# A change to a kernel

A Trainium2 kernel in Tile for eight cores. Each change is traced through the code before it is run; then its result is given, and at the end why.

## The inputs

From the reference program:

~~~python
D_MODEL = 2048
BATCH = 1
SEQ = 256
DEPTH = 1
HEAD_DIM = 128
A_HEADS = 8
DIL_PATTERNS = ((128, 1), (512, 4), (2048, 16))
B_Q_HEADS = 8
B_KV_HEADS = 2
GRID_W = 64
ROPE_THETA = 10000.0
Q_BLOCK = 128
NORM_EPS = 1e-6
PEER_HEADS = 8
PEER_N_KEYS = 128
PEER_N_EXPERTS = PEER_N_KEYS * PEER_N_KEYS
PEER_QUERY_DIM = 256
PEER_TOPK = 16
TOKEN_BLOCK = 128
A_WIDTH = A_HEADS * HEAD_DIM
B_Q_WIDTH = B_Q_HEADS * HEAD_DIM
B_KV_WIDTH = B_KV_HEADS * HEAD_DIM
MIX_WIDTH = A_WIDTH + B_Q_WIDTH
IN_COLS = 3 * A_WIDTH + B_Q_WIDTH + 2 * B_KV_WIDTH
kernel_name = "hybrid_dilated_gqa_peer_encoder"
_drawn_inputs = setup_float32
def setup_float32(seed: int = 0) -> dict:
    key = jax.random.key(0)
    ks = jax.random.split(key, 12)
    f32 = jnp.float32
    x = jax.random.normal(ks[0], (BATCH, SEQ, D_MODEL), f32)
    norm1_g = 1.0 + 0.02 * jax.random.normal(ks[1], (DEPTH, D_MODEL), f32)
    w_in = jax.random.normal(ks[2], (DEPTH, D_MODEL, IN_COLS), f32) * D_MODEL ** -0.5
    q_norm_g = 1.0 + 0.02 * jax.random.normal(ks[3], (DEPTH, HEAD_DIM), f32)
    k_norm_g = 1.0 + 0.02 * jax.random.normal(ks[4], (DEPTH, HEAD_DIM), f32)
    w_out = jax.random.normal(ks[5], (DEPTH, MIX_WIDTH, D_MODEL), f32) * MIX_WIDTH ** -0.5
    norm2_g = 1.0 + 0.02 * jax.random.normal(ks[6], (DEPTH, D_MODEL), f32)
    peer_w_query = jax.random.normal(ks[7], (DEPTH, D_MODEL, PEER_HEADS * PEER_QUERY_DIM), f32) * D_MODEL ** -0.5
    peer_sub_keys = jax.random.normal(ks[8], (DEPTH, PEER_HEADS, 2, PEER_N_KEYS, PEER_QUERY_DIM // 2), f32) * (PEER_QUERY_DIM // 2) ** -0.5
    peer_u = jax.random.normal(ks[9], (DEPTH, PEER_N_EXPERTS, D_MODEL), f32) * D_MODEL ** -0.5
    peer_v = jax.random.normal(ks[10], (DEPTH, PEER_N_EXPERTS, D_MODEL), f32) * PEER_HEADS ** -0.5
    final_norm_g = 1.0 + 0.02 * jax.random.normal(ks[11], (D_MODEL,), f32)
    return {"x": x, "norm1_g": norm1_g, "w_in": w_in, "q_norm_g": q_norm_g,
            "k_norm_g": k_norm_g, "w_out": w_out, "norm2_g": norm2_g,
            "peer_w_query": peer_w_query, "peer_sub_keys": peer_sub_keys,
            "peer_u": peer_u, "peer_v": peer_v, "final_norm_g": final_norm_g}
def setup_float32(seed=0):
    import zlib
    import numpy as np
    out = dict(_drawn_inputs(seed))
    spreads = {}
    factors = {'norm1_g': 3.409,
     'q_norm_g': 7.441,
     'k_norm_g': 8.0,
     'final_norm_g': 8.462,
     'norm2_g': 7.006}
    for name, (base, spread) in spreads.items():
        noise = np.random.default_rng([zlib.crc32(name.encode()), seed]).standard_normal(out[name].shape)
        drawn = base * np.exp(spread * noise) if base else spread * noise
        out[name] = __import__('jax').numpy.asarray(drawn.astype(out[name].dtype))
    for name, factor in factors.items():
        out[name] = (out[name] * factor).astype(out[name].dtype)
    return out
def setup_inputs():
    return {k: jnp.asarray(v).astype(jnp.bfloat16) for k, v in setup_float32(0).items()}
~~~

## The kernel

This version passes the check below. Parts that the changes do not touch are left out, as marked.

~~~python
import math
import ml_dtypes
import numpy as np
import concourse.bass as bass
from concourse import mybir
BF = mybir.dt.bfloat16
F32 = mybir.dt.float32
I32 = mybir.dt.int32
U32 = mybir.dt.uint32
FR = mybir.dt.float32r
A = mybir.AluOpType
AF = mybir.ActivationFunctionType
AX = mybir.AxisListType
G = [list(range(8))]
KB = 1024
EPS = 1e-6
SC = 128 ** -0.5
def input_shard_spec():
    return {
        "peer_u": (None, ("core_a", "core_b", "hbm"), None),
        "peer_v": (None, ("core_a", "core_b", "hbm"), None),
    }
def _consts():
    i = np.arange(128)
    ident = np.eye(128)
    iota = np.tile(i[None, :], (128, 1))
    mask = (i[:, None] // 8 == i[None, :] // 8).astype(np.float32)
    sel = [(i[None, :] == 2 * i[:, None] + j - 128 * h).astype(np.float32) for h in range(2) for j in range(2)]
    cb = np.concatenate([ident, iota, mask] + sel, axis=1).astype(ml_dtypes.bfloat16)
# ... lines 30 to 44 left out
    codes = []
# ... lines 46 to 48 left out
    codes = np.tile(np.array(codes, dtype=np.int32)[None, :], (128, 1))
    return cb, rope, np.ascontiguousarray(bias), np.ascontiguousarray(codes)
SEG = ((0, 1, 16), (1, 2, 8), (2, 4, 5), (4, 8, 3), (8, 16, 1))
MAN = {mybir.EngineType.PE, mybir.EngineType.DVE, mybir.EngineType.Activation}
NC = sum((b - a) * n for a, b, n in SEG)
def exchange(tc, out, in_, stream=None, **kw):
    with tc.collective(replica_groups=G, shared_outs=[out], sems=1, stream=stream) as cc:
        (r,) = cc.sems
        n = cc.remote_dma_broadcast_einops(out, in_, remote_sem=r, **kw)
        cc.wait_inc(r, n, acquire=[out])
def kernel(tc, ins, outs):
    nc = tc.nc
    out = outs[0]
    pid = nc.partition_id()
# ... lines 63 to 66 left out
    codes_d = nc.inline_tensor(codes_np, name="c_codes")
    with tc.sbuf_pool(name="big", bufs=1) as big, tc.sbuf_pool(name="sm", bufs=1) as sm, tc.psum_pool(name="ps", bufs=8) as pp:
        def ps(shape=(128, 512), dt=F32):
            return pp.tile(list(shape), dt, name="ps", tag="ps")
        def at(kb, shape, dt, name):
            return big.tile(list(shape), dt, name=name, offset=int(kb * KB))
        def st(shape, dt, name):
            return sm.tile(list(shape), dt, name=name)
        UT = [at(4 * i, [128, 8, 128, 2], BF, f"ut{i}") for i in range(16)]
        xt = [at(128 + 4 * t, [128, 2048], BF, f"x{t}") for t in range(2)]
        xhi = at(136, [128, 16, 256], BF, "xhi")
# ... lines 78 to 82 left out
        wva = at(46, [128, 16, 128], BF, "wva")
# ... lines 84 to 92 left out
        bias = at(26, [128, 2, 2, 256], BF, "bias")
        skn = at(25, [128, 2, 128], BF, "skn")
        wo = at(152, [128, 2, 8, 256], BF, "wo")
        wq = at(160, [128, 8, 2, 256], BF, "wq")
        x1t = [at(168 + 4 * t, [128, 8, 2, 128], BF, f"x1t{t}") for t in range(2)]
        cb = st([128, 7, 128], BF, "cb")
        g1n = st([16, 128], BF, "g1n")
        g2c = st([128, 2], BF, "g2c")
        def dep(x, y, sync=True):
            c = mybir.DependencyClass.Sync if sync else mybir.DependencyClass.NoSync
            tc.add_manual_dep(x.ins, y.ins.name, mybir.DependencyInfo(c, mybir.DependencyReason.DATA), reason="order")
        cbv = cb_d[:].rearrange("p (a b) -> p a b", a=7)
        nc.scalar.dma_start(out=cb[:, 0:1], in_=cbv[:, 0:1])
        nc.scalar.dma_start(out=g1n[:], in_=ins["norm1_g"][0].rearrange("(k p) -> k p", p=128))
        wi = ins["w_in"][0].rearrange("(k p) c -> p k c", p=128)
        kvc = 4096 + (pid // 4) * 128 + ((pid % 4) // 2) * 256 + (pid % 2) * 64
        for h in range(2):
            for t in range(2):
# ... lines 111 to 113 left out
        def load_w(w, c0):
            for h in range(4):
                nc.sync.dma_start(out=w[:, 4 * h:4 * h + 4], in_=wi[:, 4 * h:4 * h + 4, bass.ds(pid * 128 + c0, 128)])
# ... lines 117 to 123 left out
        def load_late(g1_, g2_):
            def go(d, g):
                dep(d, g)
            for h in range(4):
                go(nc.sync.dma_start(out=wva[:, 4 * h:4 * h + 4], in_=wi[:, 4 * h:4 * h + 4, bass.ds(pid * 128 + 2048, 128)]), g1_)
            go(nc.sync.dma_start(out=bias[:], in_=bias_d[bass.ds(pid, 1)].rearrange("a p (h b c) -> (a p) h b c", h=2, b=2)), g1_)
            wov = ins["w_out"][0].rearrange("(a R p) c -> p a R c", a=2, R=8)
            for a in (0, 1):
                for h in range(2):
                    go(nc.sync.dma_start(out=wo[:, a, 4 * h:4 * h + 4], in_=wov[:, a, 4 * h:4 * h + 4, bass.ds(pid * 256, 256)]), g1_)
        def load_late2():
            wqv = ins["peer_w_query"][0].rearrange("(R q i j) c -> R q i j c", R=8, q=8, i=16)
            for q in range(8):
                (nc.sync.dma_start(out=wq[:, q], in_=wqv[:, q, :, :, bass.ds(pid * 256, 256)]))
            (nc.sync.dma_start(out=skn[:], in_=ins["peer_sub_keys"][0, bass.ds(pid, 1)].rearrange("a c n d -> n (a c) d")))
            (nc.sync.dma_start(out=cb[:, 1:7], in_=cbv[:, 1:7]))
        def load_u(i, gate=None):
            u = at(64 + 4 * i, [128, 4, 512], BF, f"u{i}")
            ul = ins["peer_u"][0, 128 * i:128 * i + 128].rearrange("(c el) (a f) -> el a c f", el=32, a=4)
            for a in range(4):
                d = nc.sync.dma_start(out=u[32 * a:32 * a + 32], in_=ul[:, a])
                if gate is not None:
                    dep(d, gate)
            return u
        def trans_u(i, u):
            uu = u[:].rearrange("p c f -> p (c f)").bitcast(U32).rearrange("p (c b q i) -> p q c b i", c=4, b=2, q=8)
            nc.vector.transpose(out=UT[i][:].rearrange("p q e j -> p (q e j)").bitcast(U32).rearrange("p (q c e) -> p q c e", q=8, c=4), in_=uu)
        us = []
        idb = cb[:, 0]
# ... lines 153 to 164 left out
        nc.gpsimd.memset(wzs[:], 0.0)
        def warm(n, src=None):
            p = ps()
            for _ in range(n):
                if src is None:
                    nc.tensor.matmul(p[:], lhsT=wz[:, 0:128], rhs=wz[:], start=True, stop=True)
                else:
                    nc.tensor.matmul(p[:, 0:256], lhsT=wzs[:], rhs=src, start=True, stop=True)
        def rstd_of(ms, name, w=2, eps=True):
            if eps:
                m = st([ms.shape[0], w], F32, name + "m")
                nc.gpsimd.tensor_scalar(out=m[:], in0=ms, scalar1=EPS, scalar2=None, op0=A.add)
                ms = m[:]
            r = st([ms.shape[0], w], F32, name)
            nc.gpsimd.tensor_tensor(out=r[:], in0=ms, in1=nhalf[0:ms.shape[0], 0:w], op=A.pow)
            return r
        def diag(col, name):
            dg = at(24, [128, 2, 128], F32, name + "d") if name == "r1b" else st([128, 2, 128], F32, name + "d")
            for t in range(2):
                nc.vector.tensor_scalar(out=dg[:, t], in0=idf[:], scalar1=col[:, t:t + 1], scalar2=None, op0=A.mult)
            return dg
        def rowcast(col, name, dg):
            p = ps()
            nc.tensor.matmul(p[:, 0:256], lhsT=ones[:], rhs=dg[:].rearrange("p t n -> p (t n)"), start=True, stop=True)
            r = at(42, [128, 256], F32, name) if name == "r1b" else st([128, 256], F32, name)
            nc.scalar.copy(out=r[:], in_=p[:, 0:256])
            return r
# ... lines 192 to 199 left out
        def pt_hi(p, w, n, k):
            for t in range(2):
                nc.tensor.matmul(p[t], lhsT=xhi[:, k, 128 * t:128 * t + 128], rhs=w[:, k], start=k == 0 and t == 0, stop=False, skip_group_check=True)
        def pt_lo(p, w, n, k):
            for t in range(2):
                nc.tensor.matmul(p[t], lhsT=xlo[:, k, 128 * t:128 * t + 128], rhs=w[:, k], start=False, stop=k == 15, skip_group_check=True)
# ... lines 206 to 251 left out
        g2f = st([128, 2], F32, "g2f")
        nc.gpsimd.tensor_copy(out=g2f[:], in_=g2c[:])
        def hd_pass(p, w, x, first, last, k0=0, k1=16):
            for k in range(k0, k1):
                nc.tensor.matmul(p[:, 0:256], lhsT=w[:, k], rhs=x[:, k], start=first and k == 0, stop=last and k == 15)
# ... lines 257 to 272 left out
        def rope_tr(i, ropd):
            p = ps()
            for t in range(2):
                nc.tensor.transpose(p[:, 128 * t:128 * t + 128], ropd[:, t], idf[:])
            qt = at(22 + i, [128, 256], FR, f"bT{i}")
            nc.scalar.copy(out=qt[:], in_=p[:, 0:256])
            qkT[i] = qt
# ... lines 280 to 285 left out
        va = st([128, 2, 128], BF, "va")
        with tc.manual_schedule(engines=MAN):
# ... lines 288 to 297 left out
            for t in range(2):
                nc.vector.tensor_scalar(out=qkB[:, 1, t].rearrange("p (s f) -> p s f", s=2), in0=kvr[:, bass.ds(b4, 2), t], scalar1=r1[:, t:t + 1], scalar2=None, op0=A.mult)
            rdk = rope_norm(1, tk)
            hd_pass(pqa, wqa, xhi, True, False, 0, 8)
            rope_tr(0, rdq)
            for t in range(2):
                nc.scalar.activation(out=vb[:, t].rearrange("p (s f) -> p s f", s=2), in_=kvr[:, bass.ds(b4 + 2, 2), t], func=AF.Copy, scale=r1[:, t:t + 1])
            hd_pass(pqa, wqa, xhi, True, False, 8, 16)
            sA = [ps(), ps()]
            sB = [ps(), ps()]
            hd_pass(pqa, wqa, xlo, False, True, 0, 4)
            rope_tr(1, rdk)
            hd_pass(pqa, wqa, xlo, False, True, 4, 10)
            for t in range(2):
                nc.tensor.matmul(sB[t][:, 0:256], lhsT=qkT[0][:, 128 * t:128 * t + 128], rhs=qkT[1][:], start=True, stop=True)
            hd_pass(pqa, wqa, xlo, False, True, 10, 16)
            for t in range(2):
                for h in range(2):
                    nc.tensor.matmul(sA[t][:, 0:256], lhsT=idb, rhs=bias[:, h, t], start=h == 0, stop=False)
            pva = [ps(), ps()]
            def va_pass(t, k0, k1):
                for k in range(k0, k1):
                    nc.tensor.matmul(pva[t][:, 0:128], lhsT=xhi[:, k, 128 * t:128 * t + 128], rhs=wva[:, k], start=k == 0, stop=k == 15)
            mx = st([128, 2, 2], F32, "mx")
            smx = st([128, 2, 2], F32, "smx")
            rc = st([128, 2, 2], F32, "rc")
            pe = [[at(58 + a + 0.5 * t, [128, 256], BF, f"pe{a}{t}") for t in range(2)] for a in range(2)]
            def soft1(a, sc_):
                for t in range(2):
                    nc.vector.tensor_reduce(out=mx[:, a, t:t + 1], in_=sc_[t][:, 0:256], axis=AX.X, op=A.max, negate=True)
                for t in range(2):
                    nc.scalar.activation(out=pe[a][t][:], in_=sc_[t][:, 0:256], func=AF.Exp, bias=mx[:, a, t:t + 1], scale=1.0, accum_out=smx[:, a, t:t + 1])
            def soft2(a):
                for t in range(2):
                    nc.vector.reciprocal(out=rc[:, a, t:t + 1], in_=smx[:, a, t:t + 1])
                    nc.vector.tensor_scalar(out=pe[a][t][:], in0=pe[a][t][:], scalar1=rc[:, a, t:t + 1], scalar2=None, op0=A.mult)
            def ptr(a, t):
                p = ps((128, 2, 128), BF)
                for kt in range(2):
                    nc.tensor.transpose(p[:, kt], pe[a][t][:, 128 * kt:128 * kt + 128], idb)
                pT = at(60 + a + 0.5 * t, [128, 2, 128], BF, f"pT{a}{t}")
                nc.vector.tensor_copy(out=pT[:], in_=p[:])
                return pT
            mr = [[None, None], [None, None]]
            def pv(a, t, pT, v):
                o = ps()
                for kt in range(2):
                    nc.tensor.matmul(o[:, 0:128], lhsT=v[:, kt], rhs=pT[:, kt], start=kt == 0, stop=kt == 1)
                mo = st([128, 128], BF, f"mo{a}{t}")
                g = nc.scalar.copy(out=mo[:], in_=o[:, 0:128])
                mr[a][t] = at(128 + 4 * a + 2 * t, [128, 8, 128], BF, f"mr{a}{t}")
                exchange(tc, mr[a][t][:], mo[:], stream=f"m{a}{t}", repeat="R p t -> S p R t")
                return g
            soft1(1, sB)
            nc.vector.tensor_tensor(out=qaT[:], in0=pqa[:, 0:256], in1=r1b[:], op=A.mult)
            va_pass(0, 0, 4)
            for t in range(2):
                nc.tensor.matmul(sA[t][:, 0:256], lhsT=qaT[:, 128 * t:128 * t + 128], rhs=kaT[:], start=False, stop=True)
            soft2(1)
            soft1(0, sA)
            va_pass(0, 4, 8)
            pTB = [ptr(1, 0), ptr(1, 1)]
            soft2(0)
            va_pass(0, 8, 16)
            nc.scalar.activation(out=va[:, 0], in_=pva[0][:, 0:128], func=AF.Copy, scale=r1[:, 0:1])
            pv(1, 0, pTB[0], vb)
            va_pass(1, 0, 4)
            pv(1, 1, pTB[1], vb)
            va_pass(1, 4, 14)
            pTA = [ptr(0, 0), ptr(0, 1)]
            va_pass(1, 14, 16)
            nc.scalar.activation(out=va[:, 1], in_=pva[1][:, 0:128], func=AF.Copy, scale=r1[:, 1:2])
            skp = ps((128, 2, 128), BF)
            skT = st([128, 2, 128], BF, "skT")
            for c in range(2):
                nc.tensor.transpose(skp[:, c], skn[:, c], idb)
            gate0 = pv(0, 0, pTA[0], va)
            gate1 = pv(0, 1, pTA[1], va)
            nc.scalar.copy(out=skT[:], in_=skp[:])
        us += [load_u(0), load_u(1, gate1)]
        iotai = st([128, 128], I32, "iotai")
        nc.gpsimd.iota(iotai[:], pattern=[[1, 128]], base=0, channel_multiplier=0)
        msk = st([128, 3], I32, "msk")
        for c, v in enumerate((-128, -256, 127)):
            nc.gpsimd.iota(msk[:, c:c + 1], pattern=[[0, 1]], base=v, channel_multiplier=0)
        m15 = st([128, 2], I32, "m15")
        for c, v in enumerate((240, 15)):
            nc.gpsimd.iota(m15[:, c:c + 1], pattern=[[0, 1]], base=v, channel_multiplier=0)
        iok = st([128, 2, 16, 16], BF, "iok")
        for c, v in enumerate((16, 1)):
            nc.gpsimd.iota(iok[:, c], pattern=[[v, 16], [0, 16]], base=0, channel_multiplier=0, allow_small_or_imprecise_dtypes=True)
        codes = st([128, NC], I32, "codes")
        nc.sync.dma_start(out=codes[:], in_=codes_d[:])
        fgb = at(176, [128, 256], BF, "fgb")
        x1b = st([128, 2, 256], BF, "x1b")
        x1q = at(60, [128, 2, 256], BF, "x1q")
# ... lines 394 to 396 left out
        io8 = at(56, [128, 128, 8], BF, "io8")
        nc.gpsimd.iota(io8[:], pattern=[[1, 128], [0, 8]], base=0, channel_multiplier=0, allow_small_or_imprecise_dtypes=True)
        gr_ = [at(136 + 4 * h, [128, 8, 16, 16], BF, f"grr{h}") for h in range(2)]
        gsth = [at(160 + 4 * h, [128, 8, 16, 16], BF, f"gst{h}") for h in range(2)]
        hh = [at(28 + 4 * h, [128, 16, 128], BF, f"hh{h}") for h in range(2)]
        V = [None] * 16
        def trans(i):
            trans_u(i, us[i])
        x1s = at(177, [128, 8, 2, 256], BF, "x1s")
        NRAW = 4
        def mm(i, p, q0, q1):
            for q in range(q0, q1):
                for j in range(2):
                    if i >= NRAW:
                        nc.tensor.matmul(p[:, 0:256], lhsT=UT[i][:, q, :, j], rhs=x1s[:, q, j], start=(q == 0 and j == 0), stop=(q == 7 and j == 1))
                        continue
                    for t in range(2):
                        nc.tensor.matmul(p[:, 128 * t:128 * t + 128], lhsT=UT[i][:, q, :, j], rhs=x1t[t][:, q, j], start=(q == 0 and j == 0 and t == 0), stop=(q == 7 and j == 1), skip_group_check=True)
        def evac(i, p, r2b):
            if i < NRAW:
                a = sm.tile([128, 256], F32, name="act", bufs=2)
                nc.vector.tensor_tensor(out=a[:], in0=p[:, 0:256], in1=r2b[:], op=A.mult)
                nc.scalar.activation(out=hT[:, i], in_=a[:], func=AF.Gelu_apprx_tanh)
            else:
                nc.scalar.activation(out=hT[:, i], in_=p[:, 0:256], func=AF.Gelu_apprx_tanh)
        def chunk(i, r2b):
            p = ps()
            mm(i, p, 0, 8)
            evac(i, p, r2b)
        with tc.manual_schedule(engines=MAN):
# ... lines 427 to 429 left out
            for t in range(2):
                for j in range(2):
                    nc.tensor.matmul(px[t][j][:, 0:128], lhsT=xsv[:, t, j], rhs=idb, start=True, stop=False)
                    for R in range(8):
                        nc.tensor.matmul(px[t][j][:, 0:128], lhsT=wos[:, 1, R, j], rhs=mr[1][t][:, R], start=False, stop=False)
            trans(0)
            x1gs = [st([128, 2, 128], BF, f"x1g{t}") for t in range(2)]
            for t in range(2):
                for j in range(2):
                    for R in range(8):
                        nc.tensor.matmul(px[t][j][:, 0:128], lhsT=wos[:, 0, R, j], rhs=mr[0][t][:, R], start=False, stop=R == 7)
                nc.vector.tensor_scalar(out=x1gs[t][:, 0], in0=px[t][0][:, 0:128], scalar1=g2f[:, 0:1], scalar2=None, op0=A.mult)
                gate = nc.scalar.activation(out=x1gs[t][:, 1], in_=px[t][1][:, 0:128], func=AF.Copy, scale=g2f[:, 1:2])
                exchange(tc, x1t[t][:], x1gs[t][:], stream=f"x1{t}", repeat="R (x i) j t -> S (R i) x j t", sizes=dict(i=16))
            for t in range(2):
                for j in range(2):
                    nc.scalar.activation(out=x1q[:, j, 128 * t:128 * t + 128], in_=px[t][j][:, 0:128], func=AF.Square, scale=2048 ** -0.5)
            p = ps()
            for t in range(2):
                for j in range(2):
                    nc.tensor.matmul(p[:, t:t + 1], lhsT=x1q[:, j, 128 * t:128 * t + 128], rhs=onb[:], start=j == 0, stop=j == 1)
            ss2p = st([128, 2], F32, "ss2p")
            gate = nc.vector.tensor_scalar(out=ss2p[:], in0=p[:, 0:2], scalar1=EPS / 8, scalar2=None, op0=A.add)
            ss2r = st([128, 8, 2], F32, "ss2r")
            exchange(tc, ss2r[:], ss2p[:], stream="ss", repeat="R p t -> S p R t")
            trans(1)
            for t in range(2):
                for j in range(2):
                    nc.scalar.copy(out=x1b[:, j, 128 * t:128 * t + 128], in_=px[t][j][:, 0:128])
            x1r = st([128, 8, 2, 32], BF, "x1r")
            exchange(tc, x1r[:], x1b[:], stream="xr", rearrange="R m j (S t) -> S m R j t")
            us += [load_u(i, gate) for i in range(2, 12)]
            ss2 = st([128, 2], F32, "ss2")
            nc.vector.tensor_reduce(out=ss2[:], in_=ss2r[:].rearrange("p R t -> p t R"), axis=AX.X, op=A.add)
            r2 = rstd_of(ss2[:], "r2", 2, False)
            qTb = at(132, [128, 2, 256], BF, "qTb")
            pq = [ps(), ps()]
            def query(c, t):
                sl = slice(128 * t, 128 * t + 128)
                for q in range(8):
                    for j in range(2):
                        nc.tensor.matmul(pq[c][:, sl], lhsT=wq[:, q, j, 128 * c:128 * c + 128], rhs=x1t[t][:, q, j], start=(q == 0 and j == 0), stop=(q == 7 and j == 1))
                if t == 1:
                    nc.scalar.copy(out=qTb[:, c], in_=pq[c][:, 0:256])
            query(0, 0)
            query(1, 0)
            query(0, 1)
            query(1, 1)
            dg2 = diag(r2, "r2b")
            trans(2)
            trans(3)
            r2b = rowcast(r2, "r2b", dg2)
            pc = [ps() for _ in range(4)]
            p = ps()
            for t in range(2):
                for c in range(2):
                    nc.tensor.matmul(p[:, 256 * t + 128 * c:256 * t + 128 * c + 128], lhsT=qTb[:, c, 128 * t:128 * t + 128], rhs=skT[:, c], start=True, stop=True)
            sci = at(128, [128, 4, 128], I32, "sc")
            sc = sci[:].bitcast(F32)
            for q in range(0, 8, 2):
                for t in range(2):
                    nc.gpsimd.tensor_tensor(out=x1s[:, q:q + 2, :, 128 * t:128 * t + 128], in0=x1t[t][:, q:q + 2], in1=r2b[:, 128 * t:128 * t + 128].unsqueeze(1).unsqueeze(1).to_broadcast([128, 2, 2, 128]), op=A.mult)
            x1c = st([128, 2, 32, 8], BF, "x1c")
            for j in range(2):
                nc.gpsimd.tensor_copy(out=x1c[:, j], in_=x1r[:, :, j].rearrange("p c t -> p t c"))
            nc.vector.scalar_tensor_tensor(out=sci[:], in0=p[:].bitcast(I32).rearrange("p (a n) -> p a n", a=4), scalar=msk[:, 0:1], in1=iotai[:].unsqueeze(1).to_broadcast([128, 4, 128]), op0=A.bitwise_and, op1=A.bitwise_or)
            for i in range(4):
                mm(i, pc[i], 0, 8)
            top = st([128, 2, 2, 16], F32, "top")
            scr = st([128, 4, 128], F32, "scr")
            tc4 = [(t, c) for t in range(2) for c in range(2)]
            for t, c in tc4:
                nc.vector.max(out=top[:, t, c, 0:8], in_=sc[:, 2 * t + c])
            trans(4)
            for t, c in tc4:
                nc.vector.match_replace(out=scr[:, 2 * t + c], in_to_replace=top[:, t, c, 0:8], in_values=sc[:, 2 * t + c], imm_value=-3e38)
            for t, c in tc4:
                nc.vector.max(out=top[:, t, c, 8:16], in_=scr[:, 2 * t + c])
            evac(0, pc[0], r2b)
            idxi = st([128, 2, 2, 16], I32, "idxi")
            nc.vector.tensor_tensor(out=idxi[:].rearrange("p t c n -> p (t c n)"), in0=top[:].bitcast(I32).rearrange("p t c n -> p (t c n)"), in1=msk[:, 2:3].to_broadcast([128, 64]), op=A.bitwise_and)
            idr = at(54, [128, 2, 2, 16, 16], BF, "idr")
            for c in range(2):
                nc.scalar.copy(out=idr[:, c], in_=idxi[:, :, c].unsqueeze(3).to_broadcast([128, 2, 16, 16]))
            cand = st([128, 2, NC], F32, "cand")
            o = 0
            for a0, a1, nq in SEG:
                na = a1 - a0
                nc.vector.tensor_tensor(
                    out=cand[:, :, o:o + na * nq].rearrange("p t (a b) -> p t a b", a=na),
                    in0=top[:, :, 0, a0:a1].unsqueeze(3).to_broadcast([128, 2, na, nq]),
                    in1=top[:, :, 1, 0:nq].unsqueeze(2).to_broadcast([128, 2, na, nq]), op=A.add)
                o += na * nq
            ci = cand[:].bitcast(I32)
            nc.vector.scalar_tensor_tensor(out=ci, in0=ci, scalar=msk[:, 1:2], in1=codes[:].unsqueeze(1).to_broadcast([128, 2, NC]), op0=A.bitwise_and, op1=A.bitwise_or)
            evac(1, pc[1], r2b)
            best = st([128, 2, 16], F32, "best")
            for t in range(2):
                nc.vector.max(out=best[:, t, 0:8], in_=cand[:, t])
            nbm = st([128, 2], F32, "nbm")
            nc.vector.scalar_tensor_tensor(out=nbm[:], in0=best[:, :, 0], scalar=-1.0, in1=r2[:], op0=A.mult, op1=A.mult)
            for t in range(2):
                nc.vector.match_replace(out=scr[:, t, 0:NC], in_to_replace=best[:, t, 0:8], in_values=cand[:, t], imm_value=-3e38)
            for t in range(2):
                nc.vector.max(out=best[:, t, 8:16], in_=scr[:, t, 0:NC])
            gz = st([128, 2], F32, "gz")
            ge = st([128, 2, 16], F32, "ge")
            nc.scalar.activation(out=gz[:, 0:1], in_=nhalf[:, 0:1], func=AF.Exp)
            for t in range(2):
                nc.scalar.activation(out=ge[:, t], in_=best[:, t], func=AF.Exp, bias=nbm[:, t:t + 1], scale=r2[:, t:t + 1], accum_out=gz[:, t:t + 1])
            evac(2, pc[2], r2b)
            pqi = st([128, 2, 2, 16], I32, "pqi")
            pqf = st([128, 2, 2, 16], BF, "pqf")
            for c in range(2):
                nc.vector.tensor_tensor(out=pqi[:, c], in0=best[:].bitcast(I32), in1=m15[:, c:c + 1].unsqueeze(2).to_broadcast([128, 2, 16]), op=A.bitwise_and)
            nc.vector.tensor_copy(out=pqf[:], in_=pqi[:])
            L = st([128, 2, 48], F32, "L")
            eq = at(130, [128, 2, 2, 16, 16], BF, "eq")
            trans(5)
            for c in range(2):
                nc.vector.tensor_tensor(out=eq[:, c], in0=pqf[:, c].unsqueeze(2).to_broadcast([128, 2, 16, 16]), in1=iok[:, c].unsqueeze(1).to_broadcast([128, 2, 16, 16]), op=A.is_equal)
            eqf = eq[:].rearrange("p c t a k -> p (c t a k)")
            nc.vector.tensor_tensor(out=eqf, in0=eqf, in1=idr[:].rearrange("p c t a k -> p (c t a k)"), op=A.mult)
            evac(3, pc[3], r2b)
            eq4 = eq[:].rearrange("p c t a k -> p (c t) (a k)")
            for w in (128, 64, 32):
                nc.vector.tensor_tensor(out=eq4[:, :, 0:w], in0=eq4[:, :, 0:w], in1=eq4[:, :, w:2 * w], op=A.add)
            nc.vector.tensor_tensor(out=L[:].rearrange("p t (a k) -> p a t k", a=3)[:, 0:2], in0=eq[:, :, :, 0], in1=eq[:, :, :, 1], op=A.add)
            gr = st([128, 2], F32, "gr")
            nc.vector.reciprocal(out=gr[:], in_=gz[:])
            for t in range(2):
                nc.vector.tensor_scalar(out=L[:, t, 32:48], in0=ge[:, t], scalar1=gr[:, t:t + 1], scalar2=None, op0=A.mult)
            trans(6)
            trans(7)
            chunk(4, r2b)
            p5 = ps()
            mm(5, p5, 0, 4)
            p = ps()
            for t in range(2):
                nc.tensor.transpose(p[0:48, 128 * t:128 * t + 128], L[:, t], idf[:])
            LT = at(134, [48, 256], F32, "LT")
            gate2 = nc.scalar.copy(out=LT[:], in_=p[0:48, 0:256])
            mm(5, p5, 4, 8)
            evac(5, p5, r2b)
            Lr = st([128, 3, 32], F32, "Lr")
            exchange(tc, Lr[:], LT[:], stream="L", rearrange="R (a j) (S t) -> S (R j) a t", sizes=dict(a=3))
            us += [load_u(i, gate2) for i in range(12, 16)]
            chunk(6, r2b)
            for i in range(16):
                V[i] = at(64 + 4 * i, [128, 2048], BF, f"v{i}")
            def load_v(i, h, g):
                d = nc.sync.dma_start(out=V[i][:, 1024 * h:1024 * h + 1024], in_=ins["peer_v"][0, 128 * i:128 * i + 128, 1024 * h:1024 * h + 1024])
                if g is not None:
                    dep(d, g)
            nLr = st([128, 2, 32], F32, "nLr")
            nc.gpsimd.tensor_scalar(out=nLr[:], in0=Lr[:, 1:3], scalar1=-1.0, scalar2=None, op0=A.mult)
            Lb = st([128, 3, 32], BF, "Lb")
            nc.vector.tensor_copy(out=Lb[:], in_=Lr[:])
            def onehots(b):
                sl = slice(8 * b, 8 * b + 8)
                nc.vector.tensor_tensor(out=ohA[:, b], in0=io8[:], in1=Lb[:, 0, sl].unsqueeze(1).to_broadcast([128, 128, 8]), op=A.is_equal)
                nc.vector.tensor_tensor(out=ohB[:, b, :, 4:8], in0=io8[:, :, 4:8], in1=Lb[:, 1, 8 * b + 4:8 * b + 8].unsqueeze(1).to_broadcast([128, 128, 4]), op=A.is_equal)
                nc.vector.tensor_tensor(out=ohB[:, b, :, 4:8], in0=ohB[:, b, :, 4:8], in1=Lb[:, 2, 8 * b + 4:8 * b + 8].unsqueeze(1).to_broadcast([128, 128, 4]), op=A.mult)
                for k in range(4):
                    t = 8 * b + k
                    if k < 2:
                        ab = sm.tile([128, 128], BF, name="ab", bufs=2)
                        nc.scalar.activation(out=ab[:], in_=cb[:, 1], func=AF.Abs, bias=nLr[:, 0, t:t + 1])
                        nc.scalar.activation(out=ohB[:, b, :, k], in_=ab[:], func=AF.Relu, bias=Lr[:, 2, t:t + 1], scale=nLr[:, 1, t:t + 1])
                    else:
                        nc.gpsimd.tensor_scalar(out=ohB[:, b, :, k], in0=cb[:, 1], scalar1=Lr[:, 1, t:t + 1], scalar2=Lr[:, 2, t:t + 1], op0=A.is_equal, op1=A.mult)
            def gmm(b):
                for u in range(2):
                    p = ps((128, 4, 128))
                    for t in range(4):
                        nc.tensor.matmul(p[:, t], lhsT=ohB[:, b, :, 4 * u + t], rhs=ohA[:, b, :, 4 * u + t], start=True, stop=True)
                    t0 = 8 * (b % 2) + 4 * u
                    gg = nc.scalar.copy(out=gsth[b // 2][:].rearrange("p s i t -> p t s i")[:, t0:t0 + 4], in_=p[:].rearrange("p t (s i) -> p t s i", s=8))
                if b % 2:
                    exchange(tc, gr_[b // 2][:], gsth[b // 2][:], stream=f"G{b // 2}", rearrange="R p S i t -> S p R i t")
                return gg
            onehots(0)
            trans(8)
            chunk(7, r2b)
            onehots(1)
            trans(9)
            chunk(8, r2b)
            gmm(0)
            onehots(2)
            trans(10)
            chunk(9, r2b)
            gate3 = gmm(1)
            onehots(3)
# ... lines 623 to 637 left out
            T = (16, 8, 8)
# ... lines 639 to 648 left out
            def hmul(h):
                for i in range(16):
                    o = hh[h][:, i]
                    o = o.rearrange("p (R t) -> p R t", R=8) if h == 0 else o.rearrange("p (a R t) -> p R a t", a=2, R=8)
                    a0, a1 = hT[:, i].rearrange("p (R t) -> p R t", R=8)[:, :, 16 * h:16 * h + 16], gr_[h][:, :, i]
                    if h:
                        a0, a1 = a0.rearrange("p R (a t) -> p R a t", a=2), a1.rearrange("p R (a t) -> p R a t", a=2)
                    nc.vector.tensor_tensor(out=o, in0=a0, in1=a1, op=A.mult)
# ... lines 657 to 659 left out
            def vmm(h, g, c0):
                n = 64 if h in (1, 2) else 128
                hx = hh[0] if h == 0 else hh[1]
                b0 = 64 if h == 2 else 0
                p = ps((128, 2, n))
                for c in range(2):
                    d0 = 256 * (c0 + c) + 128 * g
                    for i in range(16):
                        nc.tensor.matmul(p[:, c], lhsT=V[i][:, d0:d0 + 128], rhs=hx[:, i, b0:b0 + n], start=i == 0, stop=i == 15)
                e = nc.scalar.copy if (c0 // 2) % 2 else nc.vector.tensor_copy
                e(out=po[h][g][:, c0:c0 + 2], in_=p[:])
            def send(h, g):
                src = part0[g][:] if h == 0 else part[h][g]
                exchange(tc, pr[h][g][:], src, stream=f"p{g}", rearrange="R p S t c -> S p R t c")
            def ysum(h, g):
                yo = y[h][0:8 * T[h], 128 * g:128 * g + 128]
                for j in range(2):
                    nc.tensor.matmul(yo, lhsT=x1c[:, j, T0[h]:T0[h] + T[h]].rearrange("p t c -> p (t c)"), rhs=cb[:, 3 + 2 * g + j], start=j == 0, stop=False)
                for R in range(8):
                    nc.tensor.matmul(yo, lhsT=pr[h][g][:, R].rearrange("p t c -> p (t c)"), rhs=idb, start=False, stop=R == 7)
            def fin1(h):
                n = 8 * T[h]
                ysq = at(37 + h, [128, 256], F32, f"ysq{h}")
                nc.scalar.activation(out=ysq[0:n], in_=y[h][0:n, 0:256], func=AF.Square, scale=2048 ** -0.5, accum_out=yss[0:n, h:h + 1])
            def fin2(h):
                n = 8 * T[h]
                p = ps()
                nc.tensor.matmul(p[0:n, 0:1], lhsT=mkf[0:n, 0:n], rhs=yss[0:n, h:h + 1], start=True, stop=True)
                yt = st([n, 1], F32, f"yt{h}")
                nc.vector.tensor_scalar(out=yt[:], in0=p[0:n, 0:1], scalar1=EPS, scalar2=None, op0=A.add)
                r3 = rstd_of(yt[:], f"r3{h}", 1, False)
                yo = at(40 + 0.5 * h, [n, 256], BF, f"yo{h}")
                nc.vector.scalar_tensor_tensor(out=yo[:], in0=y[h][0:n, 0:256], scalar=r3[:, 0:1], in1=fgb[0:n], op0=A.mult, op1=A.mult)
                exchange(tc, yr[h][:], yo[:], stream="y", repeat="R p f -> S p R f")
# ... lines 694 to 733 left out
~~~

## The check

Each version is built for the chip and then run in the instruction-level simulator with its race detector on. The run must end, and the outputs must be finite and agree with the reference within bounds. A version can fail by a data race, a semaphore race, a deadlock, NaN or inf, wrong values, a read of memory that it has not written, or a refusal by the build. The simulator fills memory that was never written with NaN and refuses most reads of bytes that still belong to an earlier tile. Tile gives a tile its slot at its first write; tiles of one tag take their slots in the order in which the code first writes them, while other ready work may be reordered; a deadlock over slots is found when the kernel is built.

## Change 1, to the kernel above

~~~diff
--- before.py
+++ after.py
@@ -94,10 +94,11 @@
         skn = at(25, [128, 2, 128], BF, "skn")
         wo = at(152, [128, 2, 8, 256], BF, "wo")
         wq = at(160, [128, 8, 2, 256], BF, "wq")
-        x1t = [at(168 + 4 * t, [128, 8, 2, 128], BF, f"x1t{t}") for t in range(2)]
+        x1t = [[at(168 + 4 * t + 2 * j, [128, 8, 128], BF, f"x1t{t}{j}") for j in range(2)] for t in range(2)]
         cb = st([128, 7, 128], BF, "cb")
         g1n = st([16, 128], BF, "g1n")
         g2c = st([128, 2], BF, "g2c")
+        codes = st([128, NC], I32, "codes")
         def dep(x, y, sync=True):
             c = mybir.DependencyClass.Sync if sync else mybir.DependencyClass.NoSync
             tc.add_manual_dep(x.ins, y.ins.name, mybir.DependencyInfo(c, mybir.DependencyReason.DATA), reason="order")
@@ -135,8 +136,11 @@
             wqv = ins["peer_w_query"][0].rearrange("(R q i j) c -> R q i j c", R=8, q=8, i=16)
             for q in range(8):
                 (nc.sync.dma_start(out=wq[:, q], in_=wqv[:, q, :, :, bass.ds(pid * 256, 256)]))
-            (nc.sync.dma_start(out=skn[:], in_=ins["peer_sub_keys"][0, bass.ds(pid, 1)].rearrange("a c n d -> n (a c) d")))
-            (nc.sync.dma_start(out=cb[:, 1:7], in_=cbv[:, 1:7]))
+        def load_skn(g):
+            dep(nc.sync.dma_start(out=skn[:], in_=ins["peer_sub_keys"][0, bass.ds(pid, 1)].rearrange("a c n d -> n (a c) d")), g)
+        def load_cb(g):
+            dep(nc.sync.dma_start(out=cb[:, 1:7], in_=cbv[:, 1:7]), g)
+            dep(nc.sync.dma_start(out=codes[:], in_=codes_d[:]), g)
         def load_u(i, gate=None):
             u = at(64 + 4 * i, [128, 4, 512], BF, f"u{i}")
             ul = ins["peer_u"][0, 128 * i:128 * i + 128].rearrange("(c el) (a f) -> el a c f", el=32, a=4)
@@ -305,7 +309,13 @@
             hd_pass(pqa, wqa, xhi, True, False, 8, 16)
             sA = [ps(), ps()]
             sB = [ps(), ps()]
+            pvab = ps()
+            pva = [pvab[:, 0:128], pvab[:, 128:256]]
+            def va_pass(t, k0, k1):
+                for k in range(k0, k1):
+                    nc.tensor.matmul(pva[t], lhsT=xhi[:, k, 128 * t:128 * t + 128], rhs=wva[:, k], start=k == 0 and t == 0, stop=k == 15, skip_group_check=True)
             hd_pass(pqa, wqa, xlo, False, True, 0, 4)
+            va_pass(0, 0, 8)
             rope_tr(1, rdk)
             hd_pass(pqa, wqa, xlo, False, True, 4, 10)
             for t in range(2):
@@ -314,21 +324,18 @@
             for t in range(2):
                 for h in range(2):
                     nc.tensor.matmul(sA[t][:, 0:256], lhsT=idb, rhs=bias[:, h, t], start=h == 0, stop=False)
-            pva = [ps(), ps()]
-            def va_pass(t, k0, k1):
-                for k in range(k0, k1):
-                    nc.tensor.matmul(pva[t][:, 0:128], lhsT=xhi[:, k, 128 * t:128 * t + 128], rhs=wva[:, k], start=k == 0, stop=k == 15)
             mx = st([128, 2, 2], F32, "mx")
             smx = st([128, 2, 2], F32, "smx")
             rc = st([128, 2, 2], F32, "rc")
             pe = [[at(58 + a + 0.5 * t, [128, 256], BF, f"pe{a}{t}") for t in range(2)] for a in range(2)]
-            def soft1(a, sc_):
+            def smax(a, sc_):
                 for t in range(2):
                     nc.vector.tensor_reduce(out=mx[:, a, t:t + 1], in_=sc_[t][:, 0:256], axis=AX.X, op=A.max, negate=True)
+            def sexp(a, sc_):
                 for t in range(2):
                     nc.scalar.activation(out=pe[a][t][:], in_=sc_[t][:, 0:256], func=AF.Exp, bias=mx[:, a, t:t + 1], scale=1.0, accum_out=smx[:, a, t:t + 1])
-            def soft2(a):
-                for t in range(2):
+            def soft2(a, ts=(0, 1)):
+                for t in ts:
                     nc.vector.reciprocal(out=rc[:, a, t:t + 1], in_=smx[:, a, t:t + 1])
                     nc.vector.tensor_scalar(out=pe[a][t][:], in0=pe[a][t][:], scalar1=rc[:, a, t:t + 1], scalar2=None, op0=A.mult)
             def ptr(a, t):
@@ -344,37 +351,34 @@
                 for kt in range(2):
                     nc.tensor.matmul(o[:, 0:128], lhsT=v[:, kt], rhs=pT[:, kt], start=kt == 0, stop=kt == 1)
                 mo = st([128, 128], BF, f"mo{a}{t}")
-                g = nc.scalar.copy(out=mo[:], in_=o[:, 0:128])
+                g = (nc.vector.tensor_copy if t else nc.scalar.copy)(out=mo[:], in_=o[:, 0:128])
                 mr[a][t] = at(128 + 4 * a + 2 * t, [128, 8, 128], BF, f"mr{a}{t}")
                 exchange(tc, mr[a][t][:], mo[:], stream=f"m{a}{t}", repeat="R p t -> S p R t")
                 return g
-            soft1(1, sB)
+            smax(1, sB)
+            sexp(1, sB)
             nc.vector.tensor_tensor(out=qaT[:], in0=pqa[:, 0:256], in1=r1b[:], op=A.mult)
-            va_pass(0, 0, 4)
+            va_pass(0, 8, 12)
             for t in range(2):
                 nc.tensor.matmul(sA[t][:, 0:256], lhsT=qaT[:, 128 * t:128 * t + 128], rhs=kaT[:], start=False, stop=True)
-            soft2(1)
-            soft1(0, sA)
-            va_pass(0, 4, 8)
+            soft2(1, (0,))
+            smax(0, sA)
+            sexp(0, sA)
+            soft2(1, (1,))
+            va_pass(0, 12, 16)
+            nc.scalar.activation(out=va[:, 0], in_=pva[0], func=AF.Copy, scale=r1[:, 0:1])
+            va_pass(1, 0, 4)
             pTB = [ptr(1, 0), ptr(1, 1)]
+            va_pass(1, 4, 10)
             soft2(0)
-            va_pass(0, 8, 16)
-            nc.scalar.activation(out=va[:, 0], in_=pva[0][:, 0:128], func=AF.Copy, scale=r1[:, 0:1])
             pv(1, 0, pTB[0], vb)
-            va_pass(1, 0, 4)
             pv(1, 1, pTB[1], vb)
-            va_pass(1, 4, 14)
+            va_pass(1, 10, 16)
+            nc.scalar.activation(out=va[:, 1], in_=pva[1], func=AF.Copy, scale=r1[:, 1:2])
             pTA = [ptr(0, 0), ptr(0, 1)]
-            va_pass(1, 14, 16)
-            nc.scalar.activation(out=va[:, 1], in_=pva[1][:, 0:128], func=AF.Copy, scale=r1[:, 1:2])
-            skp = ps((128, 2, 128), BF)
-            skT = st([128, 2, 128], BF, "skT")
-            for c in range(2):
-                nc.tensor.transpose(skp[:, c], skn[:, c], idb)
             gate0 = pv(0, 0, pTA[0], va)
             gate1 = pv(0, 1, pTA[1], va)
-            nc.scalar.copy(out=skT[:], in_=skp[:])
-        us += [load_u(0), load_u(1, gate1)]
+        us += [load_u(0, gate1)]
         iotai = st([128, 128], I32, "iotai")
         nc.gpsimd.iota(iotai[:], pattern=[[1, 128]], base=0, channel_multiplier=0)
         msk = st([128, 3], I32, "msk")
@@ -386,8 +390,6 @@
         iok = st([128, 2, 16, 16], BF, "iok")
         for c, v in enumerate((16, 1)):
             nc.gpsimd.iota(iok[:, c], pattern=[[v, 16], [0, 16]], base=0, channel_multiplier=0, allow_small_or_imprecise_dtypes=True)
-        codes = st([128, NC], I32, "codes")
-        nc.sync.dma_start(out=codes[:], in_=codes_d[:])
         fgb = at(176, [128, 256], BF, "fgb")
         x1b = st([128, 2, 256], BF, "x1b")
         x1q = at(60, [128, 2, 256], BF, "x1q")
@@ -411,7 +413,7 @@
                         nc.tensor.matmul(p[:, 0:256], lhsT=UT[i][:, q, :, j], rhs=x1s[:, q, j], start=(q == 0 and j == 0), stop=(q == 7 and j == 1))
                         continue
                     for t in range(2):
-                        nc.tensor.matmul(p[:, 128 * t:128 * t + 128], lhsT=UT[i][:, q, :, j], rhs=x1t[t][:, q, j], start=(q == 0 and j == 0 and t == 0), stop=(q == 7 and j == 1), skip_group_check=True)
+                        nc.tensor.matmul(p[:, 128 * t:128 * t + 128], lhsT=UT[i][:, q, :, j], rhs=x1t[t][j][:, q], start=(q == 0 and j == 0 and t == 0), stop=(q == 7 and j == 1), skip_group_check=True)
         def evac(i, p, r2b):
             if i < NRAW:
                 a = sm.tile([128, 256], F32, name="act", bufs=2)
@@ -438,12 +440,17 @@
                 for j in range(2):
                     for R in range(8):
                         nc.tensor.matmul(px[t][j][:, 0:128], lhsT=wos[:, 0, R, j], rhs=mr[0][t][:, R], start=False, stop=R == 7)
-                nc.vector.tensor_scalar(out=x1gs[t][:, 0], in0=px[t][0][:, 0:128], scalar1=g2f[:, 0:1], scalar2=None, op0=A.mult)
-                gate = nc.scalar.activation(out=x1gs[t][:, 1], in_=px[t][1][:, 0:128], func=AF.Copy, scale=g2f[:, 1:2])
-                exchange(tc, x1t[t][:], x1gs[t][:], stream=f"x1{t}", repeat="R (x i) j t -> S (R i) x j t", sizes=dict(i=16))
-            for t in range(2):
+                    if j == 0:
+                        nc.vector.tensor_scalar(out=x1gs[t][:, 0], in0=px[t][0][:, 0:128], scalar1=g2f[:, 0:1], scalar2=None, op0=A.mult)
+                    else:
+                        gate = nc.scalar.activation(out=x1gs[t][:, 1], in_=px[t][1][:, 0:128], func=AF.Copy, scale=g2f[:, 1:2])
+                    exchange(tc, x1t[t][j][:], x1gs[t][:, j], stream=f"x1{t}{j}", repeat="R (x i) t -> S (R i) x t", sizes=dict(i=16))
                 for j in range(2):
                     nc.scalar.activation(out=x1q[:, j, 128 * t:128 * t + 128], in_=px[t][j][:, 0:128], func=AF.Square, scale=2048 ** -0.5)
+            us += [load_u(1, gate)]
+            load_skn(gate)
+            us += [load_u(2, gate)]
+            load_cb(gate)
             p = ps()
             for t in range(2):
                 for j in range(2):
@@ -458,54 +465,61 @@
                     nc.scalar.copy(out=x1b[:, j, 128 * t:128 * t + 128], in_=px[t][j][:, 0:128])
             x1r = st([128, 8, 2, 32], BF, "x1r")
             exchange(tc, x1r[:], x1b[:], stream="xr", rearrange="R m j (S t) -> S m R j t")
-            us += [load_u(i, gate) for i in range(2, 12)]
+            us += [load_u(i, gate) for i in range(3, 12)]
             ss2 = st([128, 2], F32, "ss2")
             nc.vector.tensor_reduce(out=ss2[:], in_=ss2r[:].rearrange("p R t -> p t R"), axis=AX.X, op=A.add)
             r2 = rstd_of(ss2[:], "r2", 2, False)
             qTb = at(132, [128, 2, 256], BF, "qTb")
             pq = [ps(), ps()]
-            def query(c, t):
+            def query(t, j):
                 sl = slice(128 * t, 128 * t + 128)
-                for q in range(8):
-                    for j in range(2):
-                        nc.tensor.matmul(pq[c][:, sl], lhsT=wq[:, q, j, 128 * c:128 * c + 128], rhs=x1t[t][:, q, j], start=(q == 0 and j == 0), stop=(q == 7 and j == 1))
-                if t == 1:
-                    nc.scalar.copy(out=qTb[:, c], in_=pq[c][:, 0:256])
+                for c in range(2):
+                    for q in range(8):
+                        nc.tensor.matmul(pq[c][:, sl], lhsT=wq[:, q, j, 128 * c:128 * c + 128], rhs=x1t[t][j][:, q], start=(q == 0 and j == 0), stop=(q == 7 and j == 1))
+                    if t == 1 and j == 1:
+                        nc.scalar.copy(out=qTb[:, c], in_=pq[c][:, 0:256])
             query(0, 0)
+            query(0, 1)
             query(1, 0)
-            query(0, 1)
+            skp = ps((128, 2, 128), BF)
+            skT = st([128, 2, 128], BF, "skT")
+            for c in range(2):
+                nc.tensor.transpose(skp[:, c], skn[:, c], idb)
+            nc.scalar.copy(out=skT[:], in_=skp[:])
             query(1, 1)
             dg2 = diag(r2, "r2b")
             trans(2)
-            trans(3)
-            r2b = rowcast(r2, "r2b", dg2)
             pc = [ps() for _ in range(4)]
+            mm(0, pc[0], 0, 4)
             p = ps()
             for t in range(2):
                 for c in range(2):
                     nc.tensor.matmul(p[:, 256 * t + 128 * c:256 * t + 128 * c + 128], lhsT=qTb[:, c, 128 * t:128 * t + 128], rhs=skT[:, c], start=True, stop=True)
             sci = at(128, [128, 4, 128], I32, "sc")
             sc = sci[:].bitcast(F32)
-            for q in range(0, 8, 2):
-                for t in range(2):
-                    nc.gpsimd.tensor_tensor(out=x1s[:, q:q + 2, :, 128 * t:128 * t + 128], in0=x1t[t][:, q:q + 2], in1=r2b[:, 128 * t:128 * t + 128].unsqueeze(1).unsqueeze(1).to_broadcast([128, 2, 2, 128]), op=A.mult)
+            nc.vector.scalar_tensor_tensor(out=sci[:], in0=p[:].bitcast(I32).rearrange("p (a n) -> p a n", a=4), scalar=msk[:, 0:1], in1=iotai[:].unsqueeze(1).to_broadcast([128, 4, 128]), op0=A.bitwise_and, op1=A.bitwise_or)
+            mm(0, pc[0], 4, 8)
+            r2b = rowcast(r2, "r2b", dg2)
+            for q in range(0, 8, 4):
+                for j in range(2):
+                    for t in range(2):
+                        nc.gpsimd.tensor_tensor(out=x1s[:, q:q + 4, j, 128 * t:128 * t + 128], in0=x1t[t][j][:, q:q + 4], in1=r2b[:, 128 * t:128 * t + 128].unsqueeze(1).to_broadcast([128, 4, 128]), op=A.mult)
             x1c = st([128, 2, 32, 8], BF, "x1c")
             for j in range(2):
                 nc.gpsimd.tensor_copy(out=x1c[:, j], in_=x1r[:, :, j].rearrange("p c t -> p t c"))
-            nc.vector.scalar_tensor_tensor(out=sci[:], in0=p[:].bitcast(I32).rearrange("p (a n) -> p a n", a=4), scalar=msk[:, 0:1], in1=iotai[:].unsqueeze(1).to_broadcast([128, 4, 128]), op0=A.bitwise_and, op1=A.bitwise_or)
-            for i in range(4):
+            for i in range(1, 4):
                 mm(i, pc[i], 0, 8)
             top = st([128, 2, 2, 16], F32, "top")
             scr = st([128, 4, 128], F32, "scr")
             tc4 = [(t, c) for t in range(2) for c in range(2)]
             for t, c in tc4:
                 nc.vector.max(out=top[:, t, c, 0:8], in_=sc[:, 2 * t + c])
-            trans(4)
+            trans(3)
             for t, c in tc4:
                 nc.vector.match_replace(out=scr[:, 2 * t + c], in_to_replace=top[:, t, c, 0:8], in_values=sc[:, 2 * t + c], imm_value=-3e38)
             for t, c in tc4:
                 nc.vector.max(out=top[:, t, c, 8:16], in_=scr[:, 2 * t + c])
-            evac(0, pc[0], r2b)
+            trans(4)
             idxi = st([128, 2, 2, 16], I32, "idxi")
             nc.vector.tensor_tensor(out=idxi[:].rearrange("p t c n -> p (t c n)"), in0=top[:].bitcast(I32).rearrange("p t c n -> p (t c n)"), in1=msk[:, 2:3].to_broadcast([128, 64]), op=A.bitwise_and)
             idr = at(54, [128, 2, 2, 16, 16], BF, "idr")
@@ -522,7 +536,6 @@
                 o += na * nq
             ci = cand[:].bitcast(I32)
             nc.vector.scalar_tensor_tensor(out=ci, in0=ci, scalar=msk[:, 1:2], in1=codes[:].unsqueeze(1).to_broadcast([128, 2, NC]), op0=A.bitwise_and, op1=A.bitwise_or)
-            evac(1, pc[1], r2b)
             best = st([128, 2, 16], F32, "best")
             for t in range(2):
                 nc.vector.max(out=best[:, t, 0:8], in_=cand[:, t])
@@ -537,7 +550,7 @@
             nc.scalar.activation(out=gz[:, 0:1], in_=nhalf[:, 0:1], func=AF.Exp)
             for t in range(2):
                 nc.scalar.activation(out=ge[:, t], in_=best[:, t], func=AF.Exp, bias=nbm[:, t:t + 1], scale=r2[:, t:t + 1], accum_out=gz[:, t:t + 1])
-            evac(2, pc[2], r2b)
+            trans(5)
             pqi = st([128, 2, 2, 16], I32, "pqi")
             pqf = st([128, 2, 2, 16], BF, "pqf")
             for c in range(2):
@@ -545,12 +558,11 @@
             nc.vector.tensor_copy(out=pqf[:], in_=pqi[:])
             L = st([128, 2, 48], F32, "L")
             eq = at(130, [128, 2, 2, 16, 16], BF, "eq")
-            trans(5)
+            trans(6)
             for c in range(2):
                 nc.vector.tensor_tensor(out=eq[:, c], in0=pqf[:, c].unsqueeze(2).to_broadcast([128, 2, 16, 16]), in1=iok[:, c].unsqueeze(1).to_broadcast([128, 2, 16, 16]), op=A.is_equal)
             eqf = eq[:].rearrange("p c t a k -> p (c t a k)")
             nc.vector.tensor_tensor(out=eqf, in0=eqf, in1=idr[:].rearrange("p c t a k -> p (c t a k)"), op=A.mult)
-            evac(3, pc[3], r2b)
             eq4 = eq[:].rearrange("p c t a k -> p (c t) (a k)")
             for w in (128, 64, 32):
                 nc.vector.tensor_tensor(out=eq4[:, :, 0:w], in0=eq4[:, :, 0:w], in1=eq4[:, :, w:2 * w], op=A.add)
@@ -559,22 +571,23 @@
             nc.vector.reciprocal(out=gr[:], in_=gz[:])
             for t in range(2):
                 nc.vector.tensor_scalar(out=L[:, t, 32:48], in0=ge[:, t], scalar1=gr[:, t:t + 1], scalar2=None, op0=A.mult)
-            trans(6)
-            trans(7)
             chunk(4, r2b)
-            p5 = ps()
-            mm(5, p5, 0, 4)
+            chunk(5, r2b)
+            p6 = ps()
+            mm(6, p6, 0, 4)
             p = ps()
             for t in range(2):
                 nc.tensor.transpose(p[0:48, 128 * t:128 * t + 128], L[:, t], idf[:])
             LT = at(134, [48, 256], F32, "LT")
             gate2 = nc.scalar.copy(out=LT[:], in_=p[0:48, 0:256])
-            mm(5, p5, 4, 8)
-            evac(5, p5, r2b)
+            mm(6, p6, 4, 8)
+            evac(6, p6, r2b)
             Lr = st([128, 3, 32], F32, "Lr")
             exchange(tc, Lr[:], LT[:], stream="L", rearrange="R (a j) (S t) -> S (R j) a t", sizes=dict(a=3))
             us += [load_u(i, gate2) for i in range(12, 16)]
-            chunk(6, r2b)
+            trans(7)
+            evac(0, pc[0], r2b)
+            evac(1, pc[1], r2b)
             for i in range(16):
                 V[i] = at(64 + 4 * i, [128, 2048], BF, f"v{i}")
             def load_v(i, h, g):
@@ -609,6 +622,8 @@
                     exchange(tc, gr_[b // 2][:], gsth[b // 2][:], stream=f"G{b // 2}", rearrange="R p S i t -> S p R i t")
                 return gg
             onehots(0)
+            evac(2, pc[2], r2b)
+            evac(3, pc[3], r2b)
             trans(8)
             chunk(7, r2b)
             onehots(1)
~~~

### Trace

1. Hunks, in order.
 - `x1t` becomes four tiles `x1t[t][j]` of `[128, 8, 128]` at 168 to 176 KiB. `codes` is declared earlier.
 - `load_skn(g)` and `load_cb(g)` are split off `load_late2`; `codes` is loaded in the latter.
 - `pva` becomes two column halves of one PSUM tile, `pvab`, with `va_pass` moved up.
 - `soft1` splits into `smax`/`sexp`; `soft2` takes `ts`.
 - The `pv` evacuation goes to VectorE for t=1, the attention order is changed, and the `skp` transposes leave this block.
 - `us` starts with `load_u(0, gate1)` only.
 - `mm` indexes `x1t[t][j][:, q]`; four x1 exchanges replace two; u1, skn, u2, cb and codes load behind `gate`.
 - `query(t, j)` replaces `query(c, t)`. `mm(0)` is split, `rowcast` moves down, the `x1s` products are reshaped, `trans(3)` to `trans(7)` move, and evacs 0 to 3 move down.

2. x1 shapes. `x1t[t][j]` holds 8*128*2 = 2048 bytes, at 168, 170, 172 and 174 KiB, the same 8 KiB as before. The exchange takes `x1gs[t][:, j]`, `[128, 128]`, with `"R (x i) t -> S (R i) x t"`: i=16, x=8, R=8, so the output is `[128, 8, 128]`. That agrees with the tile. Removing j leaves the old mapping of (x, i) to partition and column. For j=0 the source is written by `nc.vector.tensor_scalar`, for j=1 by `nc.scalar.activation`, each just before its exchange. No slice is sent unwritten.

3. PSUM group in `pvab`. Does the second half start on stale sums? Trip t=0, k=0 has `start=True`, which clears the bits of the whole bank on every written quadrant. The t=0 columns 0..127 then accumulate for k=1..15. At t=1, k=0, `start` is False, and columns 128..255 still have clear bits, so that matmul overwrites; k=1..15 add. This is the idiom the Trainium skill's PSUM page gives for two groups in one bank with disjoint columns. Passes run (0: 0-8, 8-12, 12-16), then (1: 0-4, 4-10, 10-16): every k once. ScalarE's read `in_=pva[0]` shares the bank with TensorE's `va_pass(1, ...)`, but both name one tile, and Tile serializes two engines on a bank of one tensor.

4. Softmax order. `soft2(1, (0,))` and `soft2(1, (1,))` both follow `sexp(1, sB)`, and both precede `ptr(1, 0)` and `ptr(1, 1)`. `soft2(0)` precedes `ptr(0, ...)`. `va[:, 1]` is written before `pv(0, ...)`. The `mo` copy on VectorE reads PSUM and writes SBUF, which is legal. `wva`'s address and its gate g1 meet left-out lines, so whether another weight tile overlaps it cannot be settled from the print.

5. Late loads. `skn` is written by `load_skn(gate)` before `nc.tensor.transpose(skp[:, c], skn[:, c], idb)`. Its bytes at 25 KiB lie in UT[6] (24 to 28), whose first write, `trans(6)`, comes after those transposes in the code. `codes` (16+16+10+12+8 = 62 words) is loaded before `in1=codes[:]`. `cb[:, 1]` is read in `onehots`, after `load_cb`. The writer of `mkf` is left out, so whether it reads `cb[:, 2]` before `load_cb` remains unknown.

6. The `us` list. Appends give u0, then u1, u2, then 3..11, then 12..15, so `us[i]` is u_i. `trans(1)` comes after `load_u(1, gate)`, and `trans(2)` after `load_u(2, gate)`.

7. `query`. Calls run (0,0), (0,1), (1,0), (1,1). For c=0, columns 0..127 start at j=0, q=0 and stop at j=1, q=7. Columns 128..255 start only afterwards, and clearing bits then leaves the finished data in place. `qTb[:, c]` is copied only at t=1, j=1. The group stays whole.

8. `x1s`. q is 0 and 4, with j and t in 0, 1: eight products of `[128, 4, 128]`, covering all of `[128, 8, 2, 256]`. The operands are SBUF, legal for GpSimd. `r2b` is made by `rowcast` just above them.

9. PSUM slots. With evacs 0 to 3 late, `pc` holds four banks. `chunk(4)`, `chunk(5)`, `p6` and the `L` transpose take at most four more, eight in all. VectorE's step in `evac(0)` waits on none of these four, so it can release `pc[0]` independently. No cycle appears here.

10. Which `trans` precedes each `mm`? `mm(i)` reads `lhsT=UT[i][:, q, :, j]`, and the only printed writer of UT[i] is `nc.vector.transpose(out=UT[i]...)` in `trans_u`. The code order after the change is:
 - `trans(0)`, `trans(1)`, the queries, `trans(2)`, `mm(0, pc[0], 0, 4)`;
 - scores, `mm(0, pc[0], 4, 8)`, `rowcast`, the `x1s` products;
 - `for i in range(1, 4): mm(i, pc[i], 0, 8)`;
 - the four `nc.vector.max`, then `trans(3)`.

 Trip i=1 reads UT[1], written. Trip i=2 reads UT[2], written. Trip i=3, the last, reads UT[3], and `trans(3)` stands below the loop.

11. Could another line write UT[3] first? The deleted `trans(3)` stood beside `trans(2)`, above the loop. Lines 427 to 429 stand before `load_u(3, gate)`, so u3 does not yet exist in `us` there. No left-out part lies between `load_u(3, gate)` and the loop. Could Tile turn the pair around? Dependencies are recorded as instructions are traced: at the time of `mm(3)` UT[3] has no writer, and the later `trans(3)` can only be a write after that read. The manual schedule keeps TensorE and VectorE in code order, and nothing makes the matmul wait for a write not yet traced.

12. What those matmuls meet. UT[3] lies at 12 to 16 KiB and gets its place at its first write, which has not occurred. The 16 (q, j) pairs times two t read either bytes never written (NaN) or bytes left by an earlier tile. This is certain on every schedule and every core.

13. Remaining order. `chunk(4)` follows `trans(4)`, `chunk(5)` follows `trans(5)`, `mm(6)` follows `trans(6)`, `chunk(7)` follows `trans(7)`. Only index 3 is inverted.

14. Weighing. The unseen `mkf` writer and `wva` placement are possibilities only. The UT[3] read ahead of its sole write is certain and is met at the tile read itself, before any output could show NaN or wrong values. A refusal at build for a tile without a place would be the same fault met sooner. The forecast is that the version will fail on a read of memory not yet written.

Verdict before the run: it reads memory that it has not written, or goes out of bounds (chance of passing: 3 in 100).

### Result

The version read memory that it had not written, or went out of bounds.

~~~text
concourse.bass_interp.WorkerFailure: Worker process crashed during simulation: 1 (exit code 1), 2 (exit code 1), 3 (exit code 1), 4 (exit code 1), 6 (exit code 1), 7 (exit code 1), 8 (exit code 1)
Worker 1 raised RuntimeError: Attempt to read data for sbuf tensor ut3_113 (id: 9) accessed memory that's uninitialized
(The other workers' errors are in this exception's `raised`, and on stderr.)
~~~

## Trying a fix

Steps 10 to 12 found this fault: `ut3_113` in worker 1's message is UT[3], read by the last trip of `for i in range(1, 4)` before `trans(3)`. Moving only that trip below `trans(3)` supplies the order and keeps the change's VectorE sequence.

~~~diff
--- before.py
+++ after.py
@@ -508,5 +508,5 @@
             for j in range(2):
                 nc.gpsimd.tensor_copy(out=x1c[:, j], in_=x1r[:, :, j].rearrange("p c t -> p t c"))
-            for i in range(1, 4):
+            for i in range(1, 3):
                 mm(i, pc[i], 0, 8)
             top = st([128, 2, 2, 16], F32, "top")
@@ -516,4 +516,5 @@
                 nc.vector.max(out=top[:, t, c, 0:8], in_=sc[:, 2 * t + c])
             trans(3)
+            mm(3, pc[3], 0, 8)
             for t, c in tc4:
                 nc.vector.match_replace(out=scr[:, 2 * t + c], in_to_replace=top[:, t, c, 0:8], in_values=sc[:, 2 * t + c], imm_value=-3e38)
~~~

The 16 matmul pairs of index 3 now follow the writer of UT[3]. `trans(3)` waits on no result of them, so no cycle arises. PSUM first writes stay in the order `pc[1]`, `pc[2]`, `pc[3]`, then `chunk(4)`, within eight banks. `evac(3)` still follows. Remaining risks are the unprinted writer of `mkf`, the `wva` bytes and the four x1 streams; they weigh less than the cured fault. Chance of passing: 84 in 100.

The patched version passed the check.

The patched version passed the check, so the order of index 3 was the fault and no second one stood behind it; it was not run on a chip. The patch cures the fault: the 32 matmuls of index 3 must follow their weights. It gives up only their place ahead of `trans(3)`, and with it any overlap of them with the four `nc.vector.max` calls. The run shows no race, deadlock or wrong value from the rest of the change, in the simulator.

## Why change 1 failed

The rule comes from the code: `trans_u` holds the printed writer of `UT[i]`, so `trans(i)` must be traced before `mm(i, ...)`. Before the change, `trans(2)` and `trans(3)` both stood above `for i in range(4)` and protected these reads.

A chip (not run) would be harmed too: whatever bytes lie at 12 to 16 KiB would serve as the weights of chunk 3, and `hT[:, 3]` would be computed from them.

The trace in hindsight. Step 10 decided it by listing which `trans` stands above each `mm`; step 11 holds too, since no part is left out between `load_u(3, gate)` and the loop.

Step 5 is false: "16+16+10+12+8 = 62 words". The second `SEG` term is (2 - 1) * 8 = 8, so `NC` is 16 + 8 + 10 + 12 + 8 = 54. Nothing rested on it.

Step 12 left NaN or an earlier tile's bytes open; the message says uninitialized. It lists seven workers, not all eight.

The `mkf` and `wva` doubts rested on left-out lines. The patched version keeps `load_cb` and the earlier `va_pass` calls as changed and passes, which settles them for the simulator only.

To carry over. When a change moves a tile's producer, such as `trans(3)`, or one of its readers, list every read of what the producer writes by index, loops included, and check that each still stands after the producer in the code.
